# A change to a kernel

A Trainium2 kernel in raw Bass. Each change is traced through the code before it is run; then its result is given, and at the end why.

## The inputs

From the reference program:

~~~python
D_MODEL = 1024
BATCH = 1
SEQ = 512
DEPTH = 1
D_INNER = 2 * D_MODEL
D_ATTN = D_INNER // 2
D_SSM = D_INNER - D_ATTN
SB_HEAD_DIM = 64
SB_HEADS = D_ATTN // SB_HEAD_DIM
SSM_HEAD_DIM = 64
SSM_HEADS = D_SSM // SSM_HEAD_DIM
SSM_GROUPS = 2
SSM_STATE = 128
CONV_WIDTH = 4
SSD_CHUNK = 128
Q_BLOCK = 128
NORM_EPS = 1e-6
D_XBC = D_SSM + 2 * SSM_GROUPS * SSM_STATE
D_PROJ = 4 * D_ATTN + D_XBC + SSM_HEADS + D_SSM
DT_MIN = 1e-3
DT_MAX = 1e-1
DEPTH_2 = 2
N_MIXERS = 2
RWKV_HEAD = 64
RWKV_HEADS = D_MODEL // RWKV_HEAD
DECAY_LORA = 64
AAA_LORA = 64
MV_LORA = 32
GATE_LORA = 160
GN_EPS = 64e-5
N_RWKV_BRANCHES = 6
ATT_HEADS = 16
QK_HEAD = 64
V_HEAD = 64
Q_LORA = 256
KV_LORA = 128
IDX_HEADS = 8
IDX_DIM = 64
TOPK_MAX = 256
DSA_IN = Q_LORA + KV_LORA + IDX_DIM + IDX_HEADS
REL_BUCKETS = 32
REL_MAX_DIST = 128
D_FF = 2816
CONV_W = 3
DN_ALPHA = (2 * DEPTH_2) ** 0.25
DN_BETA = (8 * DEPTH_2) ** -0.25
LN_EPS = 1e-5
_drawn_inputs = setup_inputs
def setup_inputs(seed=0):
    out = dict(first_inputs(seed))
    for name, value in second_inputs(seed + 1).items():
        if name != "x":
            out[name + "_2"] = value
    return out
def setup_inputs(seed=0):
    import zlib
    import numpy as np
    out = dict(_drawn_inputs(seed))
    spreads = {}
    factors = {'conv_b': 6.389,
     'd_skip': 3.56,
     'rwkv_w1_2': 4.648,
     'rwkv_w2_2': 4.692,
     'rwkv_a0_2': 5.624,
     'rwkv_k_k_2': 8.0,
     'rwkv_k_a_2': 4.902,
     'rwkv_lnx_g_2': 8.0,
     'rwkv_lnx_b_2': 8.0,
     'dsa_q_norm_g_2': 8.0,
     'dsa_kv_norm_g_2': 8.0,
     'dsa_kidx_g_2': 8.0,
     'dsa_kidx_b_2': 8.0,
     'ffn_conv_b_2': 6.081}
    for name, (base, spread) in spreads.items():
        noise = np.random.default_rng([zlib.crc32(name.encode()), seed]).standard_normal(out[name].shape)
        drawn = base * np.exp(spread * noise) if base else spread * noise
        out[name] = jnp.asarray(drawn.astype(out[name].dtype))
    for name, factor in factors.items():
        out[name] = (out[name] * factor).astype(out[name].dtype)
    return out
~~~

## The kernel

This version passes the check below. Parts that the changes do not touch are left out, as marked.

~~~python
import numpy as np
import concourse.bass as bass
from concourse import mybir
from contextlib import ExitStack
P = 128
T = 512
D = 1024
KT = D // P
NB = T // P
HD = 64
H = D // HD
D_SSM = 1024
# ... lines 13 to 20 left out
NEG = -1e30
C0 = float(np.exp(-0.5))
BAND = T + P
TAKEN = -3e38
EXP_UP = 1 + 2e-6
SB_W = [T - P * i for i in range(NB)]
SB_AT = [0, 512, 1024, 896]
SB_N = 1280
# ... lines 29 to 42 left out
def square_constants():
# ... lines 44 to 48 left out
    pair = [(p >> (i + 1) == f >> (i + 1)) & (((p >> i) & 1) == 1) & (((f >> i) & 1) == 0) for i in range(6)]
    first_t = (p >> 1 == f >> 1) & ((p & 1) == 0) & ((f & 1) == 1)
    beside = lambda a, b: np.concatenate([np.asarray(a, np.float32), np.asarray(b, np.float32)], axis=1)
    out["lt_le64"] = beside(p < f, p <= f)
    out["first64"] = beside(pair[0], first_t)
    out["ident64"], out["pairs64_0"], out["pairs64_1"], out["pairs64_2"] = (
        beside(p == f, p == f), beside(pair[1], pair[2]), beside(pair[3], pair[4]), beside(pair[5], p == f))
    return np.concatenate([np.asarray(out[m], np.float32) for m in MATS], axis=1)
def late_constant():
    out = np.zeros((P, SB_N), np.float32)
    p, f = np.arange(P)[:, None], np.arange(P)[None, :]
    for i in range(NB):
# ... lines 61 to 67 stand in the diff
    return (np.arange(BUCKETS)[:, None] == b[None, :]).astype(np.float32)
def head_selectors():
    channel, head = np.arange(D)[:, None] // HD, np.arange(H)[None, :]
    one = (channel == head).astype(np.float32)
    return one.reshape(KT, P, H).transpose(1, 0, 2).reshape(P, KT * H), one.T
ORDER = ["xT", "cols", "squares", "late", "bucket1h", "w_ada", "w_q", "w_k", "w_v", "w_in", "w_z", "w_dt", "w_out", "w_rkv", "w_w1", "w_a1",
         "w_g1", "w_w2", "w_a2", "w_g2", "w_o", "d_in", "d_uq", "d_widx", "d_uk", "d_uv", "d_qidx", "d_wo", "rel_bias",
         "up0", "up1", "down0", "down1"]
def program(nc, A, out, stop=None, dump=None):
# ... lines 77 to 85 left out
    def sem(name):
        section.append(nc.alloc_semaphore(name))
        return section[-1]
# ... lines 89 to 92 left out
    with ctx:
        F = [sb(f"act{i}", [P, KT, T]) for i in range(5)]
# ... lines 95 to 97 left out
        small = sb("small", [P, 256])
        mod = sb("mod", [P, 24])
        stat = sb("stat", [P, 2, T])
# ... lines 101 to 117 left out
        PS = ctx.enter_context(nc.psum_tensor("banks", [P, 8, T], f32))
        late = sb("late", [P, SB_N])
        aux = sb("aux", [P, 3584])
        ctx.callback(give_up, 0)
        restore("first")
        def col(name, i):
            return cols[:, COL_AT[name] + i:COL_AT[name] + i + 1]
        def mat(name):
            return squares[:, MAT_AT[name] * P:MAT_AT[name] * P + P]
# ... lines 127 to 129 left out
        def planned(array, n_tiles, k_tiles, n_cols=P):
            for n in n_tiles:
                for k in range(0, k_tiles, 8):
                    w = min(8, k_tiles - k)
                    plan.append((array[n, :, k * n_cols:(k + w) * n_cols], w * n_cols))
# ... lines 135 to 138 left out
        planned(A["w_ada"], range(16, 24), 8)
        planned(A["w_in"], range(20), 8)
        planned(A["w_dt"], range(1), 8, 16)
        planned(A["w_z"], range(8), 8)
        planned(A["w_out"], range(16), 8)
        planned(A["w_rkv"], range(24), 8)
        planned(A["w_w1"], range(1), 8, 64)
        planned(A["w_a1"], range(1), 8, 64)
        planned(A["w_g1"], range(2), 8, 80)
# ... lines 148 to 157 stand in the diff
        weight_loaded = [nc.alloc_semaphore(f"weight_loaded{i}") for i in range(RING)]
        weight_used = nc.alloc_semaphore("weight_used")
        stored = nc.alloc_semaphore("out_stored")
        at = {"issued": 0, "used": 0, "ahead": 0}
        def next_chunk(pe):
            i = at["used"]
            pe.wait_ge(weight_loaded[i % RING], 16 * (i // RING + 1))
            at["used"] += 1
            at["ahead"] = max(0, at["ahead"] - 1)
            return ring[:, i % RING, :]
        def run_stage(*programs):
            with nc.Block() as block:
                @block.tensor
                def _(pe):
                    for p in programs:
                        p["tensor"](pe)
                @block.vector
                def _(dve):
                    for p in programs:
                        p["vector"](dve)
                @block.scalar
                def _(act):
                    for p in programs:
                        p["scalar"](act)
                @block.sync
                def _(sp):
                    stream(sp)
        def gemm_program(name, n_tiles, k_tiles, rhs, evac, n_cols=P, prepare=None, rhs_ready=None):
            per = -(-k_tiles // 8)
            first = at["used"] + at["ahead"]
# ... lines 188 to 223 left out
        def gemm(*args, **kw):
            run_stage(gemm_program(*args, **kw))
        def split_program(name, k_tiles, rhs, evac, prepare=None, rhs_ready=None):
            x_high, x_low, w_high, w_low = open_split(name, 7, 2)
            first = at["used"] + at["ahead"]
# ... lines 229 to 232 left out
            def tensor(pe):
                for k in range(k_tiles):
# ... lines 235 to 238 left out
                    for n in range(8):
                        high, low = (w[:, k % 2, n * P:(n + 1) * P] for w in (w_high, w_low))
# ... lines 241 to 280 left out
        def split_chain(name, *jobs):
            x_high, x_low, w_high, w_low = open_split(name, 7, 2)
            first = at["used"] + at["ahead"]
# ... lines 284 to 289 left out
            def tensor(pe):
                for s, (job, k) in enumerate(steps):
# ... lines 292 to 296 left out
                    for n in range(8):
                        if k == 0 and g:
                            pe.wait_ge(taken, 8 * (g - 1) + n + 1)
                        if job.get("tokens"):
                            left, right = slice(n // 2 * P, (n // 2 + 1) * P), slice(n % 2 * T, (n % 2 + 1) * T)
# ... lines 302 to 304 left out
                        else:
                            high, low = (w[:, s % 2, n * P:(n + 1) * P] for w in (w_high, w_low))
# ... lines 307 to 361 left out
        def stream(sp):
            while at["issued"] < min(len(plan), at["used"] + RING):
                i = at["issued"]
                src, w = plan[i]
                if i >= RING:
                    sp.wait_ge(weight_used, i - RING + 1)
                sp.dma_start(ring[:, i % RING, 0:w], src).then_inc(weight_loaded[i % RING], 16)
                at["issued"] += 1
        def norm_program(name, x, n_tiles, n_channels, eps, gain, write, centered=False, bias=None, scratch=None, turn=0):
            summed, squared, eps_set, fixed = sem(name + "_summed"), sem(name + "_squared"), sem(name + "_eps_set"), sem(name + "_fixed")
            centred, rooted, scaled, shifted = sem(name + "_centred"), sem(name + "_rooted"), sem(name + "_scaled"), sem(name + "_shifted")
# ... lines 373 to 378 left out
                        mm = nc.tensor.matmul(means, mat("ones"), x(i), start=i == 0, stop=i == n_tiles - 1)
# ... lines 380 to 382 left out
                    mm = nc.tensor.matmul(squares_sum, mat("ones"), sq(i), start=i == 0, stop=i == n_tiles - 1)
# ... lines 384 to 420 left out
        def norm(*args, **kw):
            run_stage(norm_program(*args, **kw)[0])
        def loads(name, pairs):
            loaded = sem(name)
            with nc.Block() as block:
                @block.scalar
                def _(act):
                    for dst, src in pairs:
                        act.dma_start(dst, src).then_inc(loaded, 16)
                    act.wait_ge(loaded, 16 * len(pairs))
                @block.sync
                def _(sp):
                    stream(sp)
        def copy_act(dst):
            return lambda eng, n, bank: nc.scalar.copy(dst(n), bank)
        def copy_dve(dst):
            return lambda eng, n, bank: nc.vector.tensor_copy(dst(n), bank)
# ... lines 438 to 444 left out
                    def _(sp):
                        sp.dma_start(dump, ap).then_inc(w, 16)
                        for i in range(RING):
                            sp.wait_ge(weight_loaded[i], 16 * len(range(i, at["issued"], RING)))
                        sp.wait_ge(w, 16)
                raise Stop
        def rows(t):
            return lambda i: t[:, i, :]
# ... lines 453 to 457 left out
        squared, summed, rooted, fixed, eps_set = (sem("norm_in_" + n) for n in ("squared", "summed", "rooted", "fixed", "eps_set"))
        scaled, shifted = sem("norm_in_scaled"), sem("norm_in_shifted")
        root, fix, eps_col, sq = stat[:, 0, :], stat[:, 1, :], small[:, 250:251], F[3]
# ... lines 461 to 470 left out
                mm = nc.tensor.matmul(PS[:, bank, at_col + n:at_col + n + 1], row_of(n), mat("ones")[:, 0:1], start=True, stop=True, skip_group_check=True)
# ... lines 472 to 479 left out
                mm = nc.tensor.matmul(PS[:, 5, :], mat("ones"), sq[:, i, :], start=i == 0, stop=i == KT - 1)
# ... lines 481 to 557 left out
        z_ready, z_copied, size_ready, exped, logged = (sem("sb_" + n) for n in ("z_ready", "z_copied", "size", "exp_done", "log_done"))
# ... lines 559 to 645 left out
                nc.vector.tensor_copy(ident_r, mat("ident")).then_inc(mats_ready, 1)
# ... lines 647 to 704 left out
            def _(sp):
                stream(sp)
        restore("after_sb")
        checkpoint("o", o[:, :, :])
        def conv_program(name, n_tiles, rhs, taps, w_col, b_col, dst, pair_out=None, split=None):
# ... lines 710 to 787 left out
                def _(dve):
                    nc.vector.tensor_tensor(dst, a, b, ALU.mult)
                @block.sync
                def _(sp):
                    stream(sp)
# ... lines 793 to 802 left out
        flat = lambda t: t[:, :, :].rearrange("p a b -> p (a b)")
# ... lines 804 to 809 left out
        first = at["used"]
        with nc.Block() as block:
            @block.tensor
            def _(pe):
                w = next_chunk(pe)
                for b in range(NB):
                    for k in range(8):
                        mm = nc.tensor.matmul(PS[:, 0, b * H:(b + 1) * H], h[:, k, b * P:(b + 1) * P], w[:, k * H:(k + 1) * H], start=k == 0, stop=k == 7)
                mm.then_inc(weight_used, 1)
            @block.scalar
            def _(act):
                nc.scalar.activation(by_block(ea_), over_blocks("a_log"), ACT.Exp).then_inc(dt_act, 1)
                act.wait_ge(dt_step, 2)
                nc.scalar.activation(m_, m_, ACT.Exp).then_inc(dt_act, 1)
                act.wait_ge(dt_act, 2)
                nc.scalar.activation(m_, m_, ACT.Ln, bias=1.0).then_inc(dt_act, 1)
            @block.vector
            def _(dve):
                dve.wait_ge(weight_used, first + 1)
                nc.vector.tensor_tensor(by_block(z_), by_block(PS[:, 0, 0:64]), over_blocks("dt_bias"), ALU.add).then_inc(dt_step, 1)
                dve.wait_ge(dt_step, 1)
                nc.vector.tensor_scalar(m_, z_, 80.0, None, ALU.min).then_inc(dt_step, 1)
                dve.wait_ge(dt_act, 3)
                nc.vector.tensor_tensor(dt_, m_, z_, ALU.max).then_inc(dt_step, 1)
                dve.wait_ge(dt_step, 3)
                nc.vector.scalar_tensor_tensor(out=da_, in0=dt_, scalar=-1.0, in1=ea_, op0=ALU.mult, op1=ALU.mult).then_inc(dt_step, 1)
            @block.sync
            def _(sp):
                stream(sp)
        y = F[5]
        state = sdt[:, 512:1536]
        acum, total, cend, etot = sdt[:, 320:336], sdt[:, 336:352], sdt[:, 352:368], sdt[:, 368:384]
# ... lines 842 to 849 left out
            def _(dve):
                nc.vector.memset(state, 0.0).then_inc(zeroed, 1)
# ... lines 852 to 860 left out
                    nc.tensor.matmul(PS[:, 0, 16:32], mat("ones"), da_c, start=True, stop=True).then_inc(cums, 1)
                    for i in range(8):
                        mm = nc.tensor.transpose(PS[:, 1 + i // 4, i % 4 * P:(i % 4 + 1) * P], xs[:, i, t0:t1], mat("ident"))
# ... lines 864 to 866 left out
                        nc.tensor.transpose(PS[:, 3, g * P:(g + 1) * P], bc[:, g, t0:t1], mat("ident"))
# ... lines 868 to 963 left out
                def _(dve):
                    nc.vector.tensor_tensor(dst[:, :, 1:T], x[:, :, 0:T - 1], x[:, :, 1:T], ALU.subtract)
                    nc.vector.tensor_scalar(dst[:, :, 0:1], x[:, :, 0:1], -1.0, None, ALU.mult)
                @block.sync
                def _(sp):
                    stream(sp)
# ... lines 970 to 976 left out
                def _(pe):
                    for n in range(8):
                        if n >= 4:
                            pe.wait_ge(taken, n - 3)
                        for j, (w, hid) in enumerate(parts):
                            mm = nc.tensor.matmul(PS[:, n % 4, :], w[:, n * P:(n + 1) * P], hid, start=j == 0, stop=j == len(parts) - 1)
                        mm.then_inc(ready, 1)
# ... lines 984 to 989 left out
                    def _(act):
                        run(act)
                else:
                    @block.vector
                    def _(dve):
                        run(dve)
# ... lines 996 to 1047 left out
        key_sums, rooted, inverted, spread, key_unit = sem("key_sums"), sem("key_rooted"), sem("key_inverted"), sem("key_spread"), sem("key_unit")
        restarted, summed, centred, gain_less, k_scaled = sem("restarted"), sem("log_summed"), sem("log_centred"), sem("gain_less"), sem("k_scaled")
# ... lines 1050 to 1167 left out
            def _(dve):
                nc.vector.memset(S_, 0.0).then_inc(s_zero, 1)
# ... lines 1170 to 1180 left out
        with nc.Block() as block:
# ... lines 1182 to 1306 left out
            def _(dve):
                def take_gram(i, n, x):
# ... lines 1309 to 1317 left out
                    bank, dst = (2 * x, with_b[c % 4]) if n in (1, 3) else (2 * x, with_k[c % 4])
# ... lines 1319 to 1403 left out
        with nc.Block() as block:
# ... lines 1405 to 1465 left out
            def _(pool):
                for n in range(8):
                    nc.gpsimd.tensor_scalar(bonus[:, n, :], bonus[:, n, :], col("lnx_b", n), None, ALU.add).then_inc(bonus_shifted, 1)
                for n in range(8):
                    pool.wait_ge(bonus_shifted, n + 1)
                    pool.wait_ge(gn_scaled, n + 1)
                    nc.gpsimd.tensor_tensor(yy[:, n, :], yy[:, n, :], bonus[:, n, :], ALU.add).then_inc(gn_shifted, 1)
            @block.scalar
            def _(act):
                for dst, src, landed in ((of_heads, A["of_heads"], heads_in), (to_heads, A["to_heads"], heads_in),
                                         (g2_[0], A["w_g2"][0:80, :], g2_in), (g2_[1], A["w_g2"][80:160, :], g2_in)):
                    act.dma_start(dst, src).then_inc(landed, 16)
                for n in range(8):
                    act.wait_ge(gn_centred, n + 1)
                    nc.scalar.activation(sq[:, n, :], yy[:, n, :], ACT.Square, scale=HD ** -0.5).then_inc(gn_squared, 1)
                act.wait_ge(weight_used, first_g + 2)
# ... lines 1482 to 1485 left out
                nc.scalar.activation(sums16, PS[0:H, 0, :], ACT.Sqrt, bias=small[0:H, 250:251]).then_inc(gn_rooted, 1)
                for n in range(8):
                    act.wait_ge(gate_out, n + 1)
                    nc.scalar.copy(gate[:, n, :], PS[:, 3 + n % 4, :]).then_inc(gate_moved, 1)
            @block.sync
            def _(sp):
                stream(sp)
        def add_to_x(e, n, b):
            return nc.vector.scalar_tensor_tensor(out=x[:, n, :], in0=x[:, n, :], scalar=ALPHA, in1=b, op0=ALU.mult, op1=ALU.add)
        def layer_norm(layer, which):
            i0 = (2 * layer + which) * 8
            return norm_program(f"ln{layer}{which}", rows(x), 8, D, 1e-5, lambda i: col("ln_g", i0 + i), rows(x), centered=True,
                 bias=lambda i: col("ln_b", i0 + i), scratch=rows(F[3]))
        def ffn(layer):
            hid = lambda i: F[1 + i // 8][:, i % 8, :]
            tile_of = lambda n: n // 2 + n % 2 * FT
            ln, ln_ready = layer_norm(layer, 0)
            parts = open_split(f"up{layer}", 5, KT)
            run_stage(ln, conv_program(f"up{layer}", 2 * FT, None, 3,
                      lambda n, j: col("ffn_conv_w", (layer * 3 + j) * 2 * FT + tile_of(n)),
                      lambda n: col("ffn_conv_b", layer * 2 * FT + tile_of(n)),
                      lambda n: F[4][:, n // 2 % 2, :] if n % 2 else hid(n // 2), pair_out=hid, split=(*parts, rows(x), ln_ready)))
            split_gemm(f"down{layer}", FT, hid, {"dve": add_to_x})
# ... lines 1509 to 1593 stand in the diff
                        act.wait_ge(sc_made, 8 * (b - 1) + i + 1)
# ... lines 1595 to 1602 stand in the diff
                        dve.wait_ge(sc_relu, 8 * (b - 1) + i + 1)
                        wcol = w_idx[:, b * 8 + i:b * 8 + i + 1]
                        if i == 0:
                            nc.vector.tensor_scalar(left(b)[:, 0:n], rel[i][:, 0:n], wcol, None, ALU.mult).then_inc(sc_added, 1)
                        else:
                            dve.wait_ge(sc_added, 9 * (b - 1) + i)
                            nc.vector.scalar_tensor_tensor(out=left(b)[:, 0:n], in0=rel[i][:, 0:n], scalar=wcol, in1=left(b)[:, 0:n],
                                                           op0=ALU.mult, op1=ALU.add).then_inc(sc_added, 1)
                    dve.wait_ge(sc_added, 9 * (b - 1) + 8)
                    nc.vector.tensor_tensor(left(b)[:, b * P:n], left(b)[:, b * P:n], mat("neg_after"), ALU.add).then_inc(sc_added, 1)
                dve.wait_ge(sc_added, 27)
                for k in range(TOPK // 8):
                    for b in range(1, NB):
                        if k:
                            dve.wait_ge(select, 6 * k - 3 + b)
                        nc.vector.max(out=best[:, 8 * b:8 * b + 8], in_=left(b)[:, 0:(b + 1) * P]).then_inc(select, 1)
                    for b in range(1, NB):
                        dve.wait_ge(select, 6 * k + b)
                        nc.vector.match_replace(out=left(b)[:, 0:(b + 1) * P], in_to_replace=best[:, 8 * b:8 * b + 8],
                                                in_values=left(b)[:, 0:(b + 1) * P], imm_value=TAKEN).then_inc(select, 1)
# ... lines 1623 to 1665 stand in the diff
                        pe.wait_ge(pt_moved, hh)
# ... lines 1667 to 1712 stand in the diff
                    nc.vector.tensor_scalar(nmx[:, 4 * p:4 * p + 4], mx[:, 4 * p:4 * p + 4], -1.0, None, ALU.mult).then_inc(negated, 1)
                    dve.wait_ge(exped, 4 * hh + 4)
                    nc.vector.reciprocal(rs[:, 4 * p:4 * p + 4], sm[:, 4 * p:4 * p + 4]).then_inc(inverted, 1)
                    dve.wait_ge(inverted, hh + 1)
# ... lines 1717 to 1756 stand in the diff
        checkpoint("x5", ALL(x))
        with nc.Block() as block:
            @block.sync
            def _(sp):
                sp.dma_start(out, ALL(x)).then_inc(stored, 16)
                sp.wait_ge(stored, 16)
def weight_tiles(w, n_cols=P):
    k, n = w.shape
# ... lines 1765 to 1769 left out
def lay_out(i):
    row = lambda v: np.broadcast_to(v.reshape(1, -1), (P, v.size))
    c = {"c": columns(i["c"]), "b_ada": columns(i["b_ada"]), "norm_in_gain": columns(i["norm_in_gain"]),
# ... lines 1773 to 1779 left out
         "kv_norm_g": columns(i["dsa_kv_norm_g_2"]), "kidx_g": columns(np.tile(i["dsa_kidx_g_2"][0], 2)),
         "kidx_b": columns(np.tile(i["dsa_kidx_b_2"][0], 2)),
         "ffn_conv_w": columns(i["ffn_conv_w_2"]), "ffn_conv_b": columns(i["ffn_conv_b_2"])}
    w_in = i["w_in"][0]
    d_in = i["dsa_w_in_2"][0]
# ... lines 1785 to 1796 left out
         "d_in": weight_tiles(np.concatenate([d_in[:, :384], d_in[:, 384:448], d_in[:, 384:448]], axis=1)),
         "d_widx": weight_tiles(d_in[:, 448:456], 8),
         "d_uq": weight_tiles(i["dsa_w_uq_2"][0]), "d_uk": i["dsa_w_uk_2"][0].reshape(H // 2, P, P).transpose(1, 0, 2).reshape(P, -1),
         "d_uv": i["dsa_w_uv_2"][0].transpose(1, 0, 2).reshape(P, -1), "d_qidx": weight_tiles(i["dsa_w_qidx_2"][0]),
# ... lines 1801 to 1817 left out
~~~

## The check

Each version is built for the chip and then run in the instruction-level simulator with its race detector on. The run must end, and the outputs must be finite and agree with the reference within bounds. A version can fail by a data race, a semaphore race, a deadlock, NaN or inf, wrong values, a read of memory that it has not written, or a refusal by the build. The simulator fills memory that was never written with NaN and refuses most reads of bytes that still belong to an earlier tile. The race detector takes semaphore waits and drains, with what follows from them, as order. Queue order serves between TensorE's matmuls and transposes, except in the row-tile case below; on another engine it does not order a compute instruction's write after an earlier compute instruction's read, whatever the distance. It also counts as data races, when nothing orders them, two engines on one PSUM bank and 32-partition quadrant, reads included; two matmuls from different row tiles of one tiling mode into one bank and quadrant; and two Pool instructions in which different Q7 cores both read or both write the same 16 partitions, the cores being counted from each operand's start partition. A wait on an engine's compute instruction covers its earlier compute instructions. Most reads of SBUF or PSUM bytes last written under another tensor's name are refused, padding included.

## Change 1, to the kernel above

~~~diff
--- before.py
+++ after.py
@@ -61,7 +61,7 @@
         out[:, SB_AT[i]:SB_AT[i] + P] = np.where(p >= f, NEG, 0)
     return out
 def bucket_constant():
-    n = np.maximum(T - 1 - np.arange(BAND), 0)
+    n = np.maximum(np.arange(BAND) - (P - 1), 0)
     nf = np.maximum(n, 1).astype(np.float32)
     large = 16 + (np.log(nf / 16) / np.log(128 / 16) * 16).astype(np.int32)
     b = np.where(n < 16, n, np.minimum(large, BUCKETS - 1))
@@ -148,10 +148,11 @@
         planned(A["w_o"], range(8), 8)
         planned(A["up0"], [i + j * FT for i in range(FT) for j in range(2)], 8)
         planned(A["down0"], range(FT), 8)
-        planned(A["d_in"], range(4), 8)
+        planned(A["d_in"], [0, 1, 3], 8)
         planned(A["d_widx"], range(1), 8, 8)
+        planned(A["d_qidx"], range(4), 2)
+        planned(A["d_in"], [2], 8)
         planned(A["d_uq"], range(8), 2)
-        planned(A["d_qidx"], range(4), 2)
         planned(A["d_wo"], range(8), 8)
         planned(A["up1"], [i + j * FT for i in range(FT) for j in range(2)], 8)
         planned(A["down1"], range(FT), 8)
@@ -1509,85 +1510,129 @@
         split_gemm("w_o", 8, rows(yy), {"dve": add_to_x})
         ffn(0)
         end_section()
-        low = F[1]
-        c_q, c_kv, k_idx = rows(low), low[:, 2, :], low[:, 3, :]
+        low, qd, qi, mask = F[1], F[2], F[3], F[4]
+        left = lambda b: F[4][:, 4 + b, :]
+        rel = [F[5][:, i, :] for i in range(8)]
+        toep = [F[6], F[7]]
+        f8 = flat(F[8])
+        uv, uk = f8[:, 0:1024], f8[:, 1024:2048]
+        f8_tile = lambda i: f8[:, 2048 + i * T:2048 + (i + 1) * T]
+        qabs = [low[:, 4 + i, :] for i in range(4)] + [qd[:, i, :] for i in range(4)] + [f8_tile(i) for i in range(4)] + [qd[:, 4 + i, :] for i in range(4)]
+        sq_q, root_q, fix_q, sq_k, root_k, fix_k = [qd[:, i, :] for i in range(2)], qd[:, 2, :], qd[:, 3, :], qd[:, 4, :], qd[:, 5, :], qd[:, 6, :]
+        var_kv, root_kv, fix_kv, sq_kv = (f8_tile(i) for i in range(4))
+        ckv, k_idx, ckv_rev, ckv_tok = low[:, 2, :], low[:, 3, :], stat[:, 0, :], aux[:, 0:T]
+        oneh, rb, band = aux[0:32, 512:512 + BAND], aux[0:32, 512 + BAND:528 + BAND], aux[0:16, 1280:1280 + BAND]
+        w_idx, best = small[:, 144:176], small[:, 176:208]
+        eps_q, eps_k = small[:, 251:252], small[:, 252:253]
+        band_dram = nc.dram_tensor("band", (H, BAND), f32, kind="Internal")
         ln, ln_ready = layer_norm(0, 1)
-        run_stage(ln, gemm_program("d_in", 4, 8, rows(x), {"act": copy_act(rows(low))}, rhs_ready=ln_ready))
-        w_idx = small[:, 144:176]
-        w_idx_taken = sem("w_idx_taken")
+        rel_bias_in, latent_w_in, band_made, band_taken, band_stored, toep_loaded = (
+            sem(n) for n in ("rel_bias_in", "latent_w_in", "band_made", "band_taken", "band_stored", "toeplitz_loaded"))
+        eps_made, d_in_taken, q_squared, q_summed, q_rooted, q_fixed, q_scaled = (
+            sem(n) for n in ("dsa_eps", "d_in_taken", "q_squared", "q_summed", "q_rooted", "q_fixed", "q_scaled"))
+        k_mean, k_centred, k_squared, k_summed, k_rooted, k_fixed, k_scaled, k_shifted = (
+            sem("kidx_" + n) for n in ("mean", "centred", "squared", "summed", "rooted", "fixed", "scaled", "shifted"))
+        w_idx_taken, qi_taken, qd_taken, sc_made, sc_relu, sc_added, select = (
+            sem(n) for n in ("w_idx_taken", "q_idx_taken", "q_taken", "index_scores_made", "index_relu", "index_added", "selected"))
+        kv_copied, kv_squared, kv_summed, kv_rooted, kv_fixed, kv_turned = (
+            sem("ckv_" + n) for n in ("copied", "squared", "summed", "rooted", "fixed", "reversed"))
+        tok_made, tok_taken, qa_made, qa_moved = sem("ckv_tok_made"), sem("ckv_tok_taken"), sem("absorbed"), sem("absorbed_moved")
         first = at["used"]
+        QI_BANK = [1, 2, 3, 6]
         with nc.Block() as block:
             @block.tensor
             def _(pe):
+                def project(bank, ready=None):
+                    w = next_chunk(pe)
+                    for k in range(8):
+                        if ready:
+                            ready(pe, k)
+                        mm = nc.tensor.matmul(PS[:, bank, :], w[:, k * P:(k + 1) * P], x[:, k, :], start=k == 0, stop=k == 7)
+                    mm.then_inc(weight_used, 1)
+                ln["tensor"](pe)
+                pe.wait_ge(rel_bias_in, 32)
+                nc.tensor.matmul(PS[0:16, 6, :], rb, oneh[:, 0:T], start=True, stop=True)
+                nc.tensor.matmul(PS[0:16, 7, 0:P], rb, oneh[:, T:BAND], start=True, stop=True).then_inc(band_made, 1)
+                project(0, ln_ready)
+                project(1)
+                project(2)
+                pe.wait_ge(band_taken, 1)
+                for i in range(2):
+                    pe.wait_ge(q_squared, i + 1)
+                    mm = nc.tensor.matmul(PS[:, 6, :], mat("ones"), sq_q[i], start=i == 0, stop=i == 1)
+                mm.then_inc(q_summed, 1)
+                pe.wait_ge(d_in_taken, 3)
+                nc.tensor.matmul(PS[:, 7, :], mat("ones"), k_idx, start=True, stop=True).then_inc(k_mean, 1)
                 w = next_chunk(pe)
                 for b in range(NB):
                     for k in range(8):
                         mm = nc.tensor.matmul(PS[:, 0, b * 8:(b + 1) * 8], x[:, k, b * P:(b + 1) * P], w[:, k * 8:(k + 1) * 8], start=k == 0, stop=k == 7)
                 mm.then_inc(weight_used, 1)
-            @block.vector
-            def _(dve):
-                dve.wait_ge(weight_used, first + 1)
-                nc.vector.tensor_scalar(w_idx, PS[:, 0, 0:32], 8 ** -0.5 * 64 ** -0.5, None, ALU.mult).then_inc(w_idx_taken, 1)
-            @block.sync
-            def _(sp):
-                stream(sp)
-        norm("norm_cq", c_q, 2, 256, 1e-6, lambda i: col("q_norm_g", i), c_q, scratch=rows(F[8]))
-        norm("norm_ckv", lambda i: c_kv, 1, P, 1e-6, lambda i: col("kv_norm_g", 0), lambda i: c_kv, scratch=rows(F[8]))
-        norm("norm_kidx", lambda i: k_idx, 1, P, 1e-5, lambda i: col("kidx_g", 0), lambda i: k_idx, centered=True,
-             bias=lambda i: col("kidx_b", 0), scratch=rows(F[8]))
-        qd, qi = F[2], F[3]
-        gemm("d_uq", 8, 2, c_q, {"act": lambda e, n, b: nc.scalar.mul(qd[:, n, :], b, HD ** -0.5)})
-        gemm("d_qidx", 4, 2, c_q, {"dve": copy_dve(rows(qi))})
-        f8 = flat(F[8])
-        uk, uv = f8[:, 0:1024], f8[:, 1024:2048]
-        qabs = [f8[:, 2048 + i * T:2048 + (i + 1) * T] for i in range(2)]
-        lg = [flat(F[3])[:, 1280 + i * SB_N:1280 + (i + 1) * SB_N] for i in range(2)]
-        rb, oneh, band = flat(F[5])[0:32, 0:16], flat(F[5])[0:32, 512:512 + BAND], flat(F[5])[0:16, 2048:2048 + BAND]
-        loads("dsa_loaded", [(rb, A["rel_bias"]), (oneh, A["bucket1h"]), (uk, A["d_uk"]), (uv, A["d_uv"])])
-        band_dram = nc.dram_tensor("band", (H, BAND), f32, kind="Internal")
-        toep = [F[6], F[7]]
-        band_made, band_taken, band_stored, toep_loaded = sem("band_made"), sem("band_taken"), sem("band_stored"), sem("toeplitz_loaded")
-        ckv_tok = aux[:, 0:T]
-        tok_made, tok_taken = sem("ckv_tok_made"), sem("ckv_tok_taken")
-        with nc.Block() as block:
-            @block.tensor
-            def _(pe):
-                nc.tensor.matmul(PS[0:16, 0, :], rb, oneh[:, 0:T], start=True, stop=True)
-                nc.tensor.matmul(PS[0:16, 1, 0:P], rb, oneh[:, T:BAND], start=True, stop=True).then_inc(band_made, 1)
-                for b in range(NB):
-                    mm = nc.tensor.transpose(PS[:, 2, b * P:(b + 1) * P], low[:, 2, b * P:(b + 1) * P], mat("ident"))
-                mm.then_inc(tok_made, 1)
-            @block.scalar
-            def _(act):
-                act.wait_ge(band_made, 1)
-                nc.scalar.copy(band, PS[0:16, 0:2, :].rearrange("p a b -> p (a b)")[:, 0:BAND]).then_inc(band_taken, 1)
-                act.wait_ge(tok_made, 1)
-                nc.scalar.copy(ckv_tok, PS[:, 2, :]).then_inc(tok_taken, 1)
-            @block.sync
-            def _(sp):
-                sp.wait_ge(band_taken, 1)
-                sp.dma_start(band_dram.ap(), band).then_inc(band_stored, 16)
-                sp.wait_ge(band_stored, 16)
-                for i in range(2):
-                    src = bass.AP(band_dram, i * 8 * BAND, [[1, P], [BAND, 8], [1, T]])
-                    sp.dma_start(toep[i][:, :, :], src).then_inc(toep_loaded, 16)
-                stream(sp)
-        mask, left = F[4], lambda b: F[4][:, 4 + b, :]
-        best = small[:, 176:208]
-        rel = [F[5][:, i, :] for i in range(8)]
-        sc_made, sc_relu, sc_added, select = sem("index_scores_made"), sem("index_relu"), sem("index_added"), sem("selected")
-        with nc.Block() as block:
-            @block.tensor
-            def _(pe):
+                pe.wait_ge(k_squared, 1)
+                nc.tensor.matmul(PS[:, 4, :], mat("ones"), sq_k, start=True, stop=True).then_inc(k_summed, 1)
+                for i in range(4):
+                    w = next_chunk(pe)
+                    for k in range(2):
+                        if i == 0:
+                            pe.wait_ge(q_scaled, k + 1)
+                        mm = nc.tensor.matmul(PS[:, QI_BANK[i], :], w[:, k * P:(k + 1) * P], low[:, k, :], start=k == 0, stop=k == 1)
+                    mm.then_inc(weight_used, 1)
+                pe.wait_ge(w_idx_taken, 1)
+                pe.wait_ge(k_shifted, 1)
+                pe.wait_ge(qi_taken, 4)
                 for b in range(1, NB):
                     n = (b + 1) * P
                     for i in range(8):
                         half_p = slice(i % 2 * HD, (i % 2 + 1) * HD)
                         if b > 1:
                             pe.wait_ge(sc_relu, 8 * (b - 2) + i + 1)
-                        nc.tensor.matmul(PS[:, i, 0:n], qi[half_p, i // 2, b * P:(b + 1) * P], low[half_p, 3, 0:n], start=True, stop=True).then_inc(sc_made, 1)
+                        nc.tensor.matmul(PS[:, i, 0:n], qi[half_p, i // 2, b * P:(b + 1) * P], k_idx[half_p, 0:n], start=True, stop=True).then_inc(sc_made, 1)
+                pe.wait_ge(sc_relu, 17)
+                project(0)
+                for n in range(8):
+                    w = next_chunk(pe)
+                    if n < 6:
+                        pe.wait_ge(sc_relu, 16 + n + 3)
+                    else:
+                        pe.wait_ge(qd_taken, n - 5)
+                    for k in range(2):
+                        mm = nc.tensor.matmul(PS[:, 2 + n % 6, :], w[:, k * P:(k + 1) * P], low[:, k, :], start=k == 0, stop=k == 1)
+                    mm.then_inc(weight_used, 1)
+                pe.wait_ge(kv_squared, 1)
+                nc.tensor.matmul(PS[:, 1, :], mat("ones"), sq_kv, start=True, stop=True).then_inc(kv_summed, 1)
+                pe.wait_ge(qd_taken, 8)
+                pe.wait_ge(latent_w_in, 32)
+                for i in range(8):
+                    if i >= 3:
+                        pe.wait_ge(qa_moved, 2 * i - 4)
+                    for j in range(2):
+                        half_p = slice(j * HD, (j + 1) * HD)
+                        nc.tensor.matmul(PS[:, 2 + 2 * (i % 3) + j, :], uk[half_p, i * P:(i + 1) * P], qd[half_p, i, :], start=True, stop=True).then_inc(qa_made, 1)
+                pe.wait_ge(kv_turned, 1)
+                for b in range(NB):
+                    mm = nc.tensor.transpose(PS[:, 0, b * P:(b + 1) * P], ckv_rev[:, T - (b + 1) * P:T - b * P], mat("ident"))
+                mm.then_inc(tok_made, 1)
             @block.scalar
             def _(act):
+                ln["scalar"](act)
+                act.wait_ge(band_made, 1)
+                nc.scalar.copy(band, PS[0:16, 6:8, :].rearrange("p a b -> p (a b)")[:, 0:BAND]).then_inc(band_taken, 1)
+                for i in range(2):
+                    act.wait_ge(d_in_taken, i + 1)
+                    nc.scalar.activation(sq_q[i], low[:, i, :], ACT.Square, scale=256 ** -0.5).then_inc(q_squared, 1)
+                act.wait_ge(eps_made, 2)
+                act.wait_ge(q_summed, 1)
+                nc.scalar.activation(root_q, PS[:, 6, :], ACT.Abs_reciprocal_sqrt, bias=eps_q).then_inc(q_rooted, 1)
+                act.wait_ge(k_centred, 1)
+                nc.scalar.activation(sq_k, k_idx, ACT.Square, scale=P ** -0.5).then_inc(k_squared, 1)
+                act.wait_ge(k_summed, 1)
+                nc.scalar.activation(root_k, PS[:, 4, :], ACT.Abs_reciprocal_sqrt, bias=eps_k).then_inc(k_rooted, 1)
+                for i in range(4):
+                    if i == 1:
+                        act.wait_ge(k_scaled, 1)
+                        nc.scalar.activation(k_idx, k_idx, ACT.Identity, bias=col("kidx_b", 0)).then_inc(k_shifted, 1)
+                    act.wait_ge(weight_used, first + 5 + i)
+                    nc.scalar.copy(qi[:, i, :], PS[:, QI_BANK[i], :]).then_inc(qi_taken, 1)
                 for b in range(1, NB):
                     n = (b + 1) * P
                     for i in range(8):
@@ -1595,8 +1640,51 @@
                         if b > 1:
                             act.wait_ge(sc_added, 9 * (b - 2) + i + 1)
                         nc.scalar.activation(rel[i][:, 0:n], PS[:, i, 0:n], ACT.Relu).then_inc(sc_relu, 1)
+                act.wait_ge(weight_used, first + 9)
+                nc.scalar.activation(sq_kv, PS[:, 0, :], ACT.Square, scale=P ** -0.5).then_inc(kv_squared, 1)
+                nc.scalar.copy(ckv, PS[:, 0, :]).then_inc(kv_copied, 1)
+                for n in range(8):
+                    act.wait_ge(weight_used, first + 10 + n)
+                    nc.scalar.mul(qd[:, n, :], PS[:, 2 + n % 6, :], HD ** -0.5).then_inc(qd_taken, 1)
+                act.wait_ge(kv_summed, 1)
+                nc.scalar.activation(root_kv, PS[:, 1, :], ACT.Abs_reciprocal_sqrt, bias=eps_q).then_inc(kv_rooted, 1)
+                nc.scalar.activation(var_kv, PS[:, 1, :], ACT.Identity, bias=eps_q).then_inc(kv_rooted, 1)
+                for i in range(8):
+                    if i == 4:
+                        act.wait_ge(kv_fixed, 5)
+                        nc.scalar.mul(ckv_rev[:, ::-1], ckv, col("kv_norm_g", 0)).then_inc(kv_turned, 1)
+                    act.wait_ge(qa_made, 2 * i + 2)
+                    for j in range(2):
+                        nc.scalar.copy(qabs[2 * i + j], PS[:, 2 + 2 * (i % 3) + j, :]).then_inc(qa_moved, 1)
+                act.wait_ge(tok_made, 1)
+                nc.scalar.copy(ckv_tok, PS[:, 0, :]).then_inc(tok_taken, 1)
             @block.vector
             def _(dve):
+                nc.vector.memset(eps_q, 1e-6).then_inc(eps_made, 1)
+                nc.vector.memset(eps_k, 1e-5).then_inc(eps_made, 1)
+                ln["vector"](dve)
+                def inverse_root(total, eps, root, fix, rooted, fixed):
+                    dve.wait_ge(rooted, 1)
+                    nc.vector.scalar_tensor_tensor(out=fix, in0=total, scalar=eps, in1=root, op0=ALU.add, op1=ALU.mult).then_inc(fixed, 1)
+                    dve.wait_ge(fixed, 1)
+                    nc.vector.scalar_tensor_tensor(out=fix, in0=fix, scalar=-0.5, in1=root, op0=ALU.mult, op1=ALU.mult).then_inc(fixed, 1)
+                    dve.wait_ge(fixed, 2)
+                    nc.vector.scalar_tensor_tensor(out=root, in0=fix, scalar=1.5, in1=root, op0=ALU.add, op1=ALU.mult).then_inc(fixed, 1)
+                    dve.wait_ge(fixed, 3)
+                for n, dst in enumerate((low[:, 0, :], low[:, 1, :], k_idx)):
+                    dve.wait_ge(weight_used, first + n + 1)
+                    nc.vector.tensor_copy(dst, PS[:, n, :]).then_inc(d_in_taken, 1)
+                dve.wait_ge(k_mean, 1)
+                nc.vector.scalar_tensor_tensor(out=k_idx, in0=PS[:, 7, :], scalar=-1.0 / P, in1=k_idx, op0=ALU.mult, op1=ALU.add).then_inc(k_centred, 1)
+                inverse_root(PS[:, 6, :], eps_q, root_q, fix_q, q_rooted, q_fixed)
+                for i in range(2):
+                    nc.vector.scalar_tensor_tensor(out=low[:, i, :], in0=low[:, i, :], scalar=col("q_norm_g", i), in1=root_q,
+                                                   op0=ALU.mult, op1=ALU.mult).then_inc(q_scaled, 1)
+                dve.wait_ge(weight_used, first + 4)
+                nc.vector.tensor_scalar(w_idx, PS[:, 0, 0:32], 8 ** -0.5 * 64 ** -0.5, None, ALU.mult).then_inc(w_idx_taken, 1)
+                inverse_root(PS[:, 4, :], eps_k, root_k, fix_k, k_rooted, k_fixed)
+                nc.vector.scalar_tensor_tensor(out=k_idx, in0=k_idx, scalar=col("kidx_g", 0), in1=root_k, op0=ALU.mult, op1=ALU.mult).then_inc(k_scaled, 1)
+                dve.wait_ge(w_idx_taken, 1)
                 for b in range(1, NB):
                     n = (b + 1) * P
                     for i in range(8):
@@ -1623,43 +1711,57 @@
                 dve.wait_ge(select, 6 * (TOPK // 8))
                 for b in range(1, NB):
                     n = (b + 1) * P
-                    nc.vector.tensor_scalar(mask[:, b, 0:n], left(b)[:, 0:n], TAKEN / 2, NEG, ALU.is_ge, ALU.mult).then_inc(select, 1)
-                nc.vector.tensor_copy(mask[:, 0, 0:P], mat("neg_after")).then_inc(select, 1)
+                    nc.vector.tensor_scalar(mask[:, b, 0:n][:, ::-1], left(b)[:, 0:n], TAKEN / 2, NEG, ALU.is_ge, ALU.mult).then_inc(select, 1)
+                nc.vector.tensor_copy(mask[:, 0, 0:P][:, ::-1], mat("neg_after")).then_inc(select, 1)
+            @block.gpsimd
+            def _(pool):
+                pool.wait_ge(kv_rooted, 2)
+                nc.gpsimd.tensor_tensor(fix_kv, var_kv, root_kv, ALU.mult).then_inc(kv_fixed, 1)
+                pool.wait_ge(kv_fixed, 1)
+                nc.gpsimd.tensor_tensor(fix_kv, fix_kv, root_kv, ALU.mult).then_inc(kv_fixed, 1)
+                pool.wait_ge(kv_fixed, 2)
+                nc.gpsimd.tensor_scalar(fix_kv, fix_kv, -0.5, 1.5, ALU.mult, ALU.add).then_inc(kv_fixed, 1)
+                pool.wait_ge(kv_fixed, 3)
+                nc.gpsimd.tensor_tensor(root_kv, fix_kv, root_kv, ALU.mult).then_inc(kv_fixed, 1)
+                pool.wait_ge(kv_fixed, 4)
+                pool.wait_ge(kv_copied, 1)
+                nc.gpsimd.tensor_tensor(ckv, ckv, root_kv, ALU.mult).then_inc(kv_fixed, 1)
             @block.sync
             def _(sp):
+                for dst, src, landed in ((rb, A["rel_bias"], rel_bias_in), (oneh, A["bucket1h"], rel_bias_in),
+                                         (uk, A["d_uk"], latent_w_in), (uv, A["d_uv"], latent_w_in)):
+                    sp.dma_start(dst, src).then_inc(landed, 16)
+                sp.wait_ge(band_taken, 1)
+                sp.dma_start(band_dram.ap(), band).then_inc(band_stored, 16)
+                sp.wait_ge(band_stored, 16)
+                for i in range(2):
+                    src = bass.AP(band_dram, i * 8 * BAND, [[1, P], [BAND, 8], [1, T]])
+                    sp.dma_start(toep[i][:, :, :], src).then_inc(toep_loaded, 16)
+                stream(sp)
                 sp.wait_ge(toep_loaded, 32)
         LG_BANK = [(2, 0), (3, 0), (2, P), (4, 0)]
         L_AT = [0, P, 3 * P, 6 * P]
         att = F[5]
-        pt_ = aux[:, T:T + SB_N]
-        olat = aux[:, 1792:2304]
-        mx, sm = small[:, 208:216], small[:, 216:224]
-        nmx, rs = small[:, 224:232], small[:, 232:240]
-        names = ["qabs_made", "qabs_moved", "logits_made", "masked", "negated", "exped", "inverted", "scaled", "turned",
+        lg = [flat(F[3])[:, SB_N:2 * SB_N], flat(F[3])[:, 2 * SB_N:3 * SB_N], flat(F[4])[:, 2048:2048 + SB_N]]
+        biased = [late[:, 0:SB_N], aux[:, 2304:3584]]
+        pt_ = [aux[:, T:T + SB_N], flat(F[3])[:, 0:SB_N]]
+        olat = [aux[:, 1792:2304], f8[:, 1024:1536]]
+        mx, sm = small[:, 176:192], small[:, 192:208]
+        nmx, rs = small[:, 208:224], small[:, 224:240]
+        names = ["biased", "logits_made", "masked", "negated", "exped", "inverted", "scaled", "turned",
                  "turned_moved", "olat_made", "olat_moved", "o_made", "o_moved"]
-        (qa_made, qa_moved, lg_made, lg_masked, negated, exped, inverted, scaled, pt_made, pt_moved, ol_made, ol_moved,
+        (bias_made, lg_made, lg_masked, negated, exped, inverted, scaled, pt_made, pt_moved, ol_made, ol_moved,
          oo_made, oo_moved) = (sem("dsa_" + n) for n in names)
         with nc.Block() as block:
             @block.tensor
             def _(pe):
-                def absorb(hh):
-                    half_p = slice(hh % 2 * HD, (hh % 2 + 1) * HD)
-                    if hh:
-                        pe.wait_ge(qa_moved, hh)
-                    if hh >= 4:
-                        pe.wait_ge(oo_moved, hh - 3)
-                    nc.tensor.matmul(PS[:, 0, :], uk[half_p, hh // 2 * P:(hh // 2 + 1) * P], qd[half_p, hh // 2, :], start=True, stop=True).then_inc(qa_made, 1)
                 def logits(hh):
-                    pe.wait_ge(qa_moved, hh + 1)
                     if hh:
                         pe.wait_ge(lg_masked, 4 * hh)
                     for b in range(NB):
                         n = (b + 1) * P
                         bank, at0 = LG_BANK[b]
-                        dst = PS[:, bank, at0:at0 + n]
-                        nc.tensor.matmul(dst, qabs[hh % 2][:, b * P:(b + 1) * P], low[:, 2, 0:n], start=True, stop=False)
-                        mm = nc.tensor.matmul(dst, mat("flip"), toep[hh // 8][:, hh % 8, T - n:T], start=False, stop=True)
-                    mm.then_inc(lg_made, 1)
+                        nc.tensor.matmul(PS[:, bank, at0:at0 + n], qabs[hh][:, b * P:(b + 1) * P], ckv_rev[:, T - n:T], start=True, stop=True).then_inc(lg_made, 1)
                 def turn(hh):
                     pe.wait_ge(scaled, 4 * hh + 4)
                     if hh:
@@ -1667,46 +1769,47 @@
                     for i in range(NB):
                         for b in range(i, NB):
                             at0 = SB_AT[i] + (b - i) * P
-                            mm = nc.tensor.transpose(PS[:, 5 + at0 // T, at0 % T:at0 % T + P], lg[hh % 2][:, L_AT[b] + i * P:L_AT[b] + (i + 1) * P], mat("ident"))
+                            mm = nc.tensor.transpose(PS[:, 5 + at0 // T, at0 % T:at0 % T + P], lg[hh % 3][:, L_AT[b] + (b - i) * P:L_AT[b] + (b - i + 1) * P], mat("ident"))
                     mm.then_inc(pt_made, 1)
                 def latent(hh):
                     pe.wait_ge(pt_moved, hh + 1)
                     if hh:
                         pe.wait_ge(ol_moved, hh)
                     for i in range(NB):
-                        mm = nc.tensor.matmul(PS[:, 1, i * P:T], ckv_tok[:, i * P:(i + 1) * P], pt_[:, SB_AT[i]:SB_AT[i] + SB_W[i]],
+                        mm = nc.tensor.matmul(PS[:, 1, i * P:T], ckv_tok[:, i * P:(i + 1) * P], pt_[hh % 2][:, SB_AT[i]:SB_AT[i] + SB_W[i]],
                                               start=i == 0, stop=i == NB - 1)
                     mm.then_inc(ol_made, 1)
-                def values(hh):
-                    pe.wait_ge(ol_moved, hh + 1)
-                    pe.wait_ge(qa_moved, min(hh + 4, H))
-                    half_p = slice(hh % 2 * HD, (hh % 2 + 1) * HD)
-                    nc.tensor.matmul(PS[half_p, 0, :], uv[:, hh * HD:(hh + 1) * HD], olat, start=True, stop=True).then_inc(oo_made, 1)
-                absorb(0)
-                absorb(1)
+                def values(pair):
+                    pe.wait_ge(ol_moved, 2 * pair + 2)
+                    if pair:
+                        pe.wait_ge(oo_moved, pair)
+                    for j in range(2):
+                        hh = 2 * pair + j
+                        nc.tensor.matmul(PS[j * HD:(j + 1) * HD, 0, :], uv[:, hh * HD:(hh + 1) * HD], olat[j], start=True, stop=True, skip_group_check=True).then_inc(oo_made, 1)
                 logits(0)
+                logits(1)
                 for hh in range(H + 1):
                     if hh + 2 < H:
-                        absorb(hh + 2)
-                    if hh + 1 < H:
-                        logits(hh + 1)
+                        logits(hh + 2)
                     if hh < H:
                         turn(hh)
+                    if hh >= 3 and hh % 2:
+                        values((hh - 3) // 2)
                     if hh:
-                        values(hh - 1)
-                    if hh < H:
-                        latent(hh)
+                        latent(hh - 1)
+                values(H // 2 - 1)
             @block.vector
             def _(dve):
                 for hh in range(H):
-                    p = hh % 2
-                    dve.wait_ge(lg_made, hh + 1)
-                    if hh >= 2:
-                        dve.wait_ge(pt_made, hh - 1)
+                    p = hh % 3
+                    if hh >= 3:
+                        dve.wait_ge(pt_made, hh - 2)
                     for b in range(NB):
                         n = (b + 1) * P
                         bank, at0 = LG_BANK[b]
-                        nc.vector.tensor_tensor_reduce(out=lg[p][:, L_AT[b]:L_AT[b] + n], in0=PS[:, bank, at0:at0 + n], in1=mask[:, b, 0:n],
+                        dve.wait_ge(bias_made, 4 * hh + b + 1)
+                        dve.wait_ge(lg_made, 4 * hh + b + 1)
+                        nc.vector.tensor_tensor_reduce(out=lg[p][:, L_AT[b]:L_AT[b] + n], in0=PS[:, bank, at0:at0 + n], in1=biased[hh % 2][:, L_AT[b]:L_AT[b] + n],
                                                        scale=1.0, scalar=-3e38, op0=ALU.add, op1=ALU.max,
                                                        accum_out=mx[:, 4 * p + b:4 * p + b + 1]).then_inc(lg_masked, 1)
                     dve.wait_ge(lg_masked, 4 * hh + 4)
@@ -1717,40 +1820,47 @@
                     for b in range(NB):
                         part = lg[p][:, L_AT[b]:L_AT[b] + (b + 1) * P]
                         nc.vector.tensor_scalar(part, part, rs[:, 4 * p + b:4 * p + b + 1], None, ALU.mult).then_inc(scaled, 1)
+            @block.gpsimd
+            def _(pool):
+                for hh in range(H):
+                    if hh >= 2:
+                        pool.wait_ge(lg_masked, 4 * (hh - 1))
+                    for b in range(NB):
+                        n = (b + 1) * P
+                        nc.gpsimd.tensor_tensor(biased[hh % 2][:, L_AT[b]:L_AT[b] + n], toep[hh // 8][:, hh % 8, 0:n], mask[:, b, 0:n], ALU.add).then_inc(bias_made, 1)
             @block.scalar
             def _(act):
-                def absorbed(hh):
-                    act.wait_ge(qa_made, hh + 1)
-                    if hh >= 2:
-                        act.wait_ge(lg_made, hh - 1)
-                    nc.scalar.copy(qabs[hh % 2], PS[:, 0, :]).then_inc(qa_moved, 1)
                 def exps(hh):
-                    p = hh % 2
+                    p = hh % 3
                     act.wait_ge(negated, hh + 1)
                     for b in range(NB):
                         part = lg[p][:, L_AT[b]:L_AT[b] + (b + 1) * P]
                         nc.scalar.activation(part, part, ACT.Exp, bias=nmx[:, 4 * p + b:4 * p + b + 1],
                                              accum_out=sm[:, 4 * p + b:4 * p + b + 1]).then_inc(exped, 1)
-                absorbed(0)
-                absorbed(1)
+                def gather(pair):
+                    act.wait_ge(oo_made, 2 * pair + 2)
+                    nc.scalar.copy(att[:, pair, :], PS[:, 0, :]).then_inc(oo_moved, 1)
                 exps(0)
+                exps(1)
                 for hh in range(H + 1):
-                    if hh + 2 < H:
-                        absorbed(hh + 2)
                     if hh < H:
                         act.wait_ge(pt_made, hh + 1)
-                        if hh:
-                            act.wait_ge(ol_made, hh)
-                        nc.scalar.copy(pt_, PS[:, 5:8, :].rearrange("p a b -> p (a b)")[:, 0:SB_N]).then_inc(pt_moved, 1)
+                        if hh >= 2:
+                            act.wait_ge(ol_made, hh - 1)
+                        nc.scalar.copy(pt_[hh % 2], PS[:, 5:8, :].rearrange("p a b -> p (a b)")[:, 0:SB_N]).then_inc(pt_moved, 1)
+                    if hh >= 3 and hh % 2:
+                        gather((hh - 3) // 2)
+                    if hh + 2 < H:
+                        exps(hh + 2)
                     if hh:
-                        act.wait_ge(oo_made, hh)
-                        half_p = slice((hh - 1) % 2 * HD, ((hh - 1) % 2 + 1) * HD)
-                        nc.scalar.copy(att[half_p, (hh - 1) // 2, :], PS[half_p, 0, :]).then_inc(oo_moved, 1)
-                    if hh + 1 < H:
-                        exps(hh + 1)
-                    if hh < H:
-                        act.wait_ge(ol_made, hh + 1)
-                        nc.scalar.copy(olat, PS[:, 1, :]).then_inc(ol_moved, 1)
+                        act.wait_ge(ol_made, hh)
+                        if hh >= 3:
+                            act.wait_ge(oo_made, 2 * ((hh - 1) // 2))
+                        nc.scalar.copy(olat[(hh - 1) % 2], PS[:, 1, :]).then_inc(ol_moved, 1)
+                gather(H // 2 - 1)
+            @block.sync
+            def _(sp):
+                stream(sp)
         split_gemm("d_wo", 8, rows(att), {"dve": add_to_x})
         ffn(1)
         run_stage(layer_norm(1, 1)[0])
~~~

### Trace

1. The hunks in order.
 - `bucket_constant`: distance becomes `arange(BAND) - (P - 1)`.
 - Weight plan: `d_in` is split into tiles [0, 1, 3] and [2]; `d_qidx` moves ahead of `d_in` [2] and `d_uq`.
 - The DSA front part becomes one block: banks 0 to 7, F[1] to F[8], `stat`, `aux`, `small`, many new semaphores, a Pool program.
 - The mask is written reversed.
 - Attention block: `lg` gets three slots, `pt_`, `olat` and `biased` two; Pool adds bias and mask; `lg_made` now counts per block b; `values` works on pairs; `turn` and the logits use reversed keys.

2. Reversed indices. `toep[p, h, t]` is band[h, p+t], so its distance is p+t-127, at most 127+511 = 638 < 640. Logit column c of block b uses `ckv_rev[:, T - n:T]`, which is key n-1-c. The query is bP+p, so the distance is p+c-127, which agrees. `mask[:, b, 0:n][:, ::-1]` puts key k at column n-1-k. `turn` takes columns (b-i)P onward, which are the keys of block i reversed; `ckv_tok` block b comes from `ckv_rev[:, T-(b+1)P:T-bP]`, the same order. The values agree.

3. Weight chunks. PE uses d_in 0, 1, 3 (first+1..3), widx (+4), four qidx (+5..8), d_in 2 (+9) and eight uq (+10..17). The plan has that order, and ACT's waits `first + 5 + i`, `first + 9` and `first + 10 + n` agree. SP waits for `band_taken` before `stream`; that needs only LN's PE, ACT and DVE programs and the rel_bias loads, so the refill is not in a cycle on the printed lines. The banks of `ln` are left out, so banks 6 and 7 against its sums cannot be decided here.

4. Query norm. DVE copies to low 0 and 1; ACT waits `d_in_taken`, PE waits `q_squared`, ACT waits `eps_made` 2 and `q_summed`, and DVE waits `q_rooted`. The eps column that DVE reads is covered through ACT's `eps_made` wait. Each of the three root steps waits for the one before. Bank 6 is rewritten for QI_BANK[3] only after `q_scaled` 2. Closed.

5. Key norm. Bank 7 is rewritten after `band_taken` and `d_in_taken` 3; `k_mean`, `k_centred`, `k_squared`, `k_summed`, `k_rooted`, `k_scaled` and `k_shifted` form one chain. ACT at i=1 waits for `k_scaled`, whose DVE predecessors need only first+4 and `k_rooted`, both earlier on PE and ACT. There is no cycle.

6. Scores, then uq. PE waits `w_idx_taken`, `k_shifted` and `qi_taken` 4 first. `project(0)` waits `sc_relu` 17, bank 0 for b=3. For n=0, bank 2 waits 19 (i=2), and for n=5, bank 7 waits 24; n=6 goes to bank 2 after `qd_taken` 1, n=7 to bank 3 after 2. Bank 1 for `kv_summed` comes after 18 has been passed. Closed.

7. Absorb. Banks are 2+2(i%3)+j: i=3 waits `qa_moved` 2, i=7 waits 10. The two row tiles go to different banks. `qabs[4..7]` overwrite qd 0..3 at i=2 and 3, after `qa_made` 6 and 8. `qabs[12..15]` overwrite qd 4..7 after 14 and 16. `qabs[8..11]` overwrite the kv scratch, and ACT waits `kv_fixed` 5 at i=4, just before. Pool waits on its own count between dependent steps. Closed.

8. Attention buffers. lg[0] and lg[1] are F[3] 1280:3840, and pt_[1] is F[3] 0:1280, `qi` being finished. lg[2] is F[4] 2048:3328, above the masks and over the finished `left`. olat[1] lies over `uk`, finished. DVE's reuse of a slot waits `pt_made` hh-2, for hh=3 the turn of head 0. `biased` is refilled after `lg_masked` 4(hh-1). Closed.

9. `olat` and pairs. For hh=3, ACT overwrites olat[0] after `oo_made` 2, which PE gives in `values(0)` at its own hh=3 before `latent(2)`. `values(0)` waits `ol_moved` 2, reached at ACT's hh=2. No cycle appears. The last `values(7)` waits 16, given at hh=16.

10. Logits banks. `LG_BANK = [(2, 0), (3, 0), (2, P), (4, 0)]`: b=0 takes bank 2 columns 0:128, and b=2 takes bank 2 columns 128:512, both over all 128 partitions. PE's `logits(hh)` waits only `lg_masked, 4 * hh` and then issues b=0..3, each with `.then_inc(lg_made, 1)`. DVE waits `dve.wait_ge(lg_made, 4 * hh + b + 1)`. Is DVE's read of b=0 ordered with PE's write of b=2?

11. Test at hh=0. After PE's b=0, `lg_made` is 1. DVE needs `bias_made` 1 and `lg_made` 1 and may read `PS[:, 2, 0:128]`. PE's b=2 matmul into bank 2 has no wait between it and b=0; it waits for no `lg_masked`. DVE's b=0 read waits 1, not 3. Neither side is ordered after the other. The removed code gave one `mm.then_inc(lg_made, 1)` after all blocks, which kept DVE off until the head's writes were over; that ordering is gone.

12. Could `bias_made` order it? Pool waits `lg_masked` of earlier heads only, never `lg_made` of this head. At hh=1 PE waits `lg_masked` 4; DVE then waits 5 on `lg_made` while PE still has b=1, 2, 3 to do, and `biased[1]` may be ready already, so a real overlap is possible. For hh=15 the thresholds are 61 for b=0 against 63 for b=2: the same gap. Disjoint columns do not help: the Trainium skill's PSUM page states that a different address in the same bank and quadrant still collides, TensorE write against VectorE read included.

13. The other side, DVE b=2 against PE, is closed: its wait 4hh+3 comes after both bank 2 writes, and the next head's b=0 waits for all four `lg_masked`. Banks 3 and 4 hold one block each. Only the b=0 read is exposed.

14. Forecast. The indices, chunk counts and aliasing close, and no cycle was found. The fault is DVE's head read of bank 2 for b=0 against PE's b=2 matmul into bank 2, unordered for every head. It is a PSUM bank conflict on all four quadrants, so a data race is expected. The unseen LN banks are the only other doubt and would give the same class.

Verdict before the run: it fails with a data race (chance of passing: 5 in 100).

### Result

The version failed with a data race.

~~~text
PsumBankConflict: PSUM bank conflict (core 0): DVE READ(banks) and the earlier PE WRITE(banks) both use PSUM bank 2, partitions 0-31, and nothing orders them: the earlier instruction is PE instruction #8982 and engine DVE is only synchronized with PE instructions through #8980.
Prior Instruction I-15380 :  PE Matmult out=[dt.float32@banks_set+1152:[[4096, 128], [1, 384]]] in=[dt.float32@stat_set+128:[[1024, 128], [1, 384]], dt.float32@act1_set+2304:[[4096, 128], [1, 128]]] start_tensor_calc=True stop_tensor_calc=True tile_size=(128, 128) tile_position=(0, 0)  update:S[dsa_logits_made]++1
Current Instruction I-15778 : DVE TENSOR_TENSOR_REDUCE_ADD_MAX wait:S[dsa_logits_made]>=1 out=[dt.float32@act3_set+1280:[[4096, 128], [1, 128]], dt.float32@small_set+176:[[256, 128], [1, 1]]] in=[dt.float32@banks_set+1024:[[4096, 128], [1, 128]], dt.float32@late_set:[[1280, 128], [1, 128]], -300000000000000000000000000000000000000, 1] isa_opcode=174 verify=True op_name=TENSOR_TENSOR_REDUCE_ADD_MAX rd1_en=True subdim=0 shape=CustomDveShape.TTSS imm2=0.0 row=1 perf_max=0 stateful=False 
~~~

## Trying a fix

Steps 10 to 12 found this fault. The message's DVE read is head 0, b=0, bank 2, admitted at `dsa_logits_made` >= 1; PE instruction #8982 is the b=2 write at column 128 of that bank, while DVE is synchronized through #8980. The first read must wait for count 4hh+3.

~~~diff
--- before.py
+++ after.py
@@ -1809,5 +1809,5 @@
                         bank, at0 = LG_BANK[b]
                         dve.wait_ge(bias_made, 4 * hh + b + 1)
-                        dve.wait_ge(lg_made, 4 * hh + b + 1)
+                        dve.wait_ge(lg_made, 4 * hh + max(b + 1, 3))
                         nc.vector.tensor_tensor_reduce(out=lg[p][:, L_AT[b]:L_AT[b] + n], in0=PS[:, bank, at0:at0 + n], in1=biased[hh % 2][:, L_AT[b]:L_AT[b] + n],
                                                        scale=1.0, scalar=-3e38, op0=ALU.add, op1=ALU.max,
~~~

DVE now starts a head only after both bank 2 writes; b=3 still waits for count 4hh+4, and the next head's writes wait for `lg_masked`. PE issues all four blocks without a wait between them, so the higher count adds no cycle. The per-block counts and the Pool bias stay. What remains is a fault in later heads or in the values that this early stop hid; the printed slot reuse appears closed, so passing is likely. Chance of passing: 87 in 100.

The patched version passed the check.

The run confirms that the count 4hh+3 closes the reported conflict and that no later fault trips the check; the patched version was not run on a chip. The patch cures the fault: DVE's b=0 read comes after both bank 2 writes. It gives up that read's overlap with PE's b=1 and b=2 matmuls. DVE's b=1 read, of bank 3, follows the b=0 read on DVE, so it too now comes after the b=2 matmul. The per-block counts stay, and b=3 keeps its own. No other printed place shows the slip.

## Why change 1 failed

The rule is in the message and on the Trainium skill's PSUM page: two engines on one bank and quadrant collide even at disjoint columns. Before the change, one increment per head, after all four blocks, kept DVE off bank 2 until it was fully written. That page records wrong data for colliding readers and an error, so a run on a chip can read wrong data when the accesses overlap; no chip run is shown.

The trace in hindsight. The forecast was right, and for the right cause. Steps 10 and 11 decided it and hold; the thresholds of step 12 for the last head, 61 against 63, recount correctly. In step 2 the bound 638 is that of the band index p+t, not of the distance p+t-127, which is at most 511. Steps 3 and 14 left the banks of `ln` open because those lines are left out; the patched version does not alter that part and passed, which settles that doubt for this check. The value, cycle and aliasing closures of steps 2 to 9 are likewise borne out by the pass, in the simulator only. No second fault showed.

To carry over. When one completion count per group is split into a count per tile, check whether tiles share a PSUM bank and a 32-partition quadrant. If they do, a read of one tile by another engine must be ordered against the write of the other: either the reader waits for that write, as in this patch, or the write waits for the read. A wait for the reader's own tile alone gives neither order when the other tile is written after it.
